# A change to a kernel

A Trainium2 kernel in Tile. Each change is traced through the code before it is run; then its result is given, and at the end why.

## The inputs

From the reference program:

~~~python
D_MODEL = 1024
BATCH = 1
SEQ = 512
DEPTH = 1
GRID_W = 64
CTX_LEN = 256
CHUNK = 64
HG_HEADS = 8
HG_DK = 128
HG_DV = 128
HG_WIDTH = HG_HEADS * HG_DK
MA_INNER = 2 * D_MODEL
MA_HEAD_DIM = 64
MA_HEADS = MA_INNER // MA_HEAD_DIM
MA_GROUPS = 8
MA_STATE = 128
MA_CONV = 5
MA_XB = MA_INNER + MA_GROUPS * MA_STATE
MA_XBC = MA_XB + MA_GROUPS * MA_STATE
PEER_HEADS = 8
PEER_NKEYS = 128
PEER_EXPERTS = PEER_NKEYS * PEER_NKEYS
PEER_TOPK = 16
PEER_DKEY = 256
PEER_BLOCK = 128
DN_ALPHA = (2.0 * DEPTH) ** 0.25
DN_BETA = (8.0 * DEPTH) ** -0.25
LN_EPS = 1e-6
STATE_SIZES = (HG_WIDTH, HG_WIDTH, HG_WIDTH, MA_XB, MA_HEADS, MA_HEADS)
READ_SIZES = (HG_WIDTH, HG_WIDTH, MA_GROUPS * MA_STATE, MA_INNER, D_MODEL, D_MODEL)
STATE_DIM = sum(STATE_SIZES)
IN_DIM = STATE_DIM + sum(READ_SIZES)
kernel_name = 'hybrid_hgrn2_ssd_peer_dit_block'
_first_inputs = setup_inputs
_narrow_inputs = setup_inputs
~~~

The reference program's inputs, by name, type and shape:

~~~text
x: float32 [1, 512, 1024]
c: float32 [1, 1024]
ctx: float32 [1, 256, 1024]
c_ctx: float32 [1024]
w_ada: float32 [1, 1024, 6144]
b_ada: float32 [1, 6144]
w_in: float32 [1, 1024, 13376]
hg_lb_logits: float32 [2, 2, 1024]
hg_norm_w: float32 [1, 128]
ma_conv_w: float32 [1, 4096, 5]
ma_conv_b: float32 [1, 4096]
ma_dt_bias: float32 [1, 2, 32]
ma_a_log: float32 [1, 2, 32]
ma_d: float32 [1, 32]
ma_norm_w: float32 [1, 2048]
w_branch_a: float32 [1, 1024, 1024]
w_branch_b: float32 [1, 2048, 1024]
w_out: float32 [1, 1024, 1024]
ln1_g: float32 [1, 1024]
ln1_b: float32 [1, 1024]
peer_wq: float32 [1, 1024, 2048]
peer_subkeys: float32 [1, 8, 2, 128, 128]
peer_u: float32 [1, 16384, 1024]
peer_v: float32 [1, 16384, 1024]
ln2_g: float32 [1, 1024]
ln2_b: float32 [1, 1024]
~~~

## The kernel

This version passes the check below. Parts that the changes do not touch are left out, as marked.

~~~python
import itertools
import math
from contextlib import ExitStack
import numpy as np
import concourse.bass as bass
import concourse.tile as tile
from concourse import mybir
F32 = mybir.dt.float32
F32R = mybir.dt.float32r
BF = mybir.dt.bfloat16
U8 = mybir.dt.uint8
I32 = mybir.dt.int32
# ... lines 13 to 18 left out
P = 128
D = 1024
KD = 8
T = 512
TT = 4
TC = 256
TA = T + TC
HEADS = 8
GROUPS = 8
EPS = 1e-6
ALPHA = 2.0 ** 0.25
EARLY = 9
NB = 1
HPLAN = ("b", "s", "s", "ss", "s", "ss", "s", "ss")
# ... lines 33 to 39 stand in the diff
    cols = []
    for h in range(HEADS):
        cols += [O_FF + h * P, O_FB + h * P, O_IV + h * P, O_Q + h * P, O_OG + h * P]
    for g in range(GROUPS):
# ... lines 44 to 47 left out
def constants():
    i = np.arange(P)
    a = i[:, None]
    b = i[None, :]
    f = np.float32
    cst = [np.eye(P), a <= b, a >= b, a > b, a < b, np.ones((P, P)), np.broadcast_to(i.astype(f)[None, :], (P, P))]
    return np.ascontiguousarray(np.concatenate([np.asarray(x).astype(f) for x in cst], 1))
C_ID, C_LE, C_GE, C_GT, C_LT, C_ONE, C_IOTA = range(7)
class K:
# ... lines 57 to 59 left out
    def pool(self, name, bufs=1, space=None):
# ... lines 61 to 65 left out
    def setup(self):
        nc, a = self.nc, self.a
        self.cp = self.pool("consts")
        self.st = nc.gpsimd
        self.wp = self.pool("weights")
        self.dram = self.pool("dram", space=DRAM)
        self.pp_cm = self.tc.tile_pool(name="psum", bufs=1, space=PSUM)
        self.pp = self.pp_cm.__enter__()
        cst = self.cp.tile([P, 7, P], F32, name="cst")
# ... lines 75 to 78 left out
        self.ones_r = self.cp.tile([P, P], F32R, name="ones_r")
        nc.vector.tensor_copy(self.ones_r, self.ones)
        self.eps = self.cp.tile([P, 1], F32, name="eps")
# ... lines 82 to 84 left out
    def split(self, hi, lo, src):
        nc = self.nc
        return (nc.scalar.activation(hi, src, AF.Copy),
                nc.vector.tensor_tensor(lo, src, hi.bitcast(F32), op=ALU.subtract))
    def weights(self, src):
        return self.weights_split(*self.weights_load(src))
    def weights_load(self, src):
        w = self.wp.tile([P, KD, P], F32, name="w_raw", bufs=3)
        return w, self.nc.sync.dma_start(w, src)
    def weights_split(self, w, ld):
        wh = self.wp.tile([P, KD, P], F32R, name="w_hi", bufs=2)
        wl = self.wp.tile([P, KD, P], F32R, name="w_lo", bufs=2)
        self.w_ins = (ld,) + self.split(wh, wl, w)
        return wh, wl
    def mm3(self, ps, wts, xh, xl, sl, first=True, last=True, ks=range(KD)):
        nc = self.nc
        wh, wl = wts
        for k in ks:
            h, l = (xh[k][:, sl], xl[k][:, sl]) if isinstance(xh, list) else (xh[:, k, sl], xl[:, k, sl])
            nc.tensor.matmul(ps, lhsT=wh[:, k], rhs=h, start=first and k == ks[0], stop=False)
            nc.tensor.matmul(ps, lhsT=wh[:, k], rhs=l, start=False, stop=False)
            nc.tensor.matmul(ps, lhsT=wl[:, k], rhs=h, start=False, stop=last and k == ks[-1])
    def ada_setup(self):
        nc, a, cp = self.nc, self.a, self.cp
        cc = cp.tile([P, 2, KD], F32, name="cc")
        nc.sync.dma_start(cc, a["cc"])
        nc.scalar.activation(cc, cc, AF.Silu)
        self.cl = cp.tile([P, KD, 32], F32, name="cl")
        for i in range(2):
            nc.vector.tensor_copy(self.cl[:, :, 16 * i:16 * i + 16], cc[:, i].unsqueeze(2).to_broadcast([P, KD, 16]))
        self.bada = cp.tile([P, 48], F32, name="bada")
# ... lines 116 to 120 left out
    def ada_cols(self, blk, row):
        nc = self.nc
        tp = self.ps().rearrange("p (a b c d) -> p a b c d", a=4, b=4, c=2)
        for q in range(4):
            nc.tensor.transpose(tp[:, q].rearrange("p a b c -> p (a b c)"), row[:, q * P:(q + 1) * P], self.ident)
        md = self.cp.tile([P, 2, 4, 4], F32, name=f"mod{blk}")
# ... lines 127 to 130 left out
    def ada_rest(self):
        nc, a = self.nc, self.a
        for blk in (1, 2):
# ... lines 134 to 136 left out
                    w = self.wp.tile([P, D], F32, name="w_raw", bufs=3)
# ... lines 138 to 140 left out
            row = self.cp.tile([P, 512], F32, name=f"ada_row{blk}")
# ... lines 142 to 159 left out
    def ps(self, tag="wk", bufs=6):
        return self.pp.tile([P, 512], F32, name=tag, bufs=bufs)
# ... lines 162 to 167 left out
        for sl in (slice(0, T), slice(T, TA))[:2 if with_ctx else 1]:
            pt = self.ps("mm", 2)[:, :sl.stop - sl.start]
            self.mm3(pt, wts, self.uh, self.ul, sl)
            yield pt
    def tmp(self):
        return self.tpool.tile([P, T], F32, name="tmp", bufs=7)
    def silu_ps(self, dst, ps, n=T):
# ... lines 175 to 177 left out
        nc.scalar.activation(h, ps, AF.Copy, scale=0.5)
        nc.scalar.activation(t, ps, AF.Tanh, scale=0.5)
# ... lines 180 to 192 left out
        nc.scalar.activation(r, ps, AF.Ln, bias=self.eps, scale=1.0 / n)
        nc.scalar.activation(r, r, AF.Exp, scale=-0.5)
        return r
    def hgrn(self):
        nc, a = self.nc, self.a
        with self.tc.tile_pool(name="o", bufs=1, side="right", reuse_waits="tile") as op:
# ... lines 199 to 210 left out
                pa = self.ps("mm", 2)
# ... lines 212 to 215 left out
    def hgrn_heads(self):
        nc, a = self.nc, self.a
        with self.tc.tile_pool(name="hg", bufs=1, reuse_waits="tile") as hp:
# ... lines 219 to 231 left out
            nc.scalar.activation(e, e, AF.Exp)
# ... lines 233 to 239 left out
            cur, before = {}, iter(())
            for _ in self.hgrn_inputs(hp, 0, fm, fa, cur):
                pass
            for h in range(HEADS):
                nxt = {}
                scan = self.hgrn_scan(hp, h, mask, hw, cur)
                if h + 1 < HEADS:
                    plan = zip(HPLAN, self.hgrn_inputs(hp, h + 1, fm, fa, nxt))
                else:
                    self.dt_proj()
                    plan = zip(HLAST, self.gate_b)
                for steps, _ in plan:
                    for c in steps:
                        next(before if c == "b" else scan, None)
                cur, before = nxt, scan
            for _ in before:
                pass
    def hgrn_inputs(self, hp, h, fm, fa, res):
        nc = self.nc
        V, A = nc.vector, nc.scalar
        mul = ALU.mult
        F = hp.tile([P, 2, TA], F32, name="hg_F", bufs=2)
        Kk = hp.tile([P, 2, TA], F32, name="hg_K", bufs=2)
        for d in range(2):
            for n, p in enumerate(self.proj(5 * h + d, True)):
                A.activation(F[:, d, :TC] if n else F[:, d, TC:], p, AF.Tanh, scale=0.5)
                if n == 0:
                    yield
            V.tensor_scalar(F[:, d], F[:, d], fm[:, d, h:h + 1], fa[:, d, h:h + 1], op0=mul, op1=ALU.add)
            V.tensor_scalar(Kk[:, d], F[:, d], -1.0, 1.0, op0=mul, op1=ALU.add)
            yield
        vT = hp.tile([P, TA], F32, name="hg_vT")
        for n, p in enumerate(self.proj(5 * h + 2, True)):
            A.activation(vT[:, :TC] if n else vT[:, TC:], p, AF.Copy)
            if n == 0:
                yield
        v = hp.tile([P, 6, P], F32, name="hg_v", bufs=2)
        for i0, n in ((0, 2), (2, 4)):
# ... lines 278 to 280 left out
            A.activation(v[:, i0:i0 + n], tp[:, :n], AF.Copy)
        yield
# ... lines 283 to 289 left out
    def hgrn_scan(self, hp, h, mask, hw, inputs):
        nc = self.nc
        V, A = nc.vector, nc.scalar
        mul = ALU.mult
# ... lines 294 to 301 left out
        ps = self.ps().rearrange("p (a b) -> p a b", b=P)
# ... lines 303 to 308 left out
        cur, off = F, 0
        for lv in range(9):
# ... lines 311 to 356 left out
            cur, off = nxt, off + nb // 2
# ... lines 358 to 366 left out
        sp = self.ps().rearrange("p (a b) -> p a b", b=P)
# ... lines 368 to 382 left out
        o = self.tmp()
        V.tensor_tensor(o, po, r, op=mul)
        V.scalar_tensor_tensor(o, o, hw, sog, op0=mul, op1=mul)
        self.split(self.oh[h], self.ol[h], o)
    def dt_proj(self):
# ... lines 388 to 390 left out
        w = self.wp.tile([P, KD, 64], F32, name="w_raw", bufs=3)
        nc.sync.dma_start(w, a["w_dt"])
        wh = self.wp.tile([P, KD, 64], F32R, name="w_hi", bufs=2)
        wl = self.wp.tile([P, KD, 64], F32R, name="w_lo", bufs=2)
        self.split(wh, wl, w)
        pt, pc = self.ps("mm", 2)[:64], self.ps("mm", 2)[:64, :TC]
        self.mm3(pt, (wh, wl), self.uh, self.ul, slice(0, T))
        self.mm3(pc, (wh, wl), self.uh, self.ul, slice(T, TA))
# ... lines 399 to 401 left out
        nc.scalar.activation(x[:, :TC], pc, AF.Identity, bias=self.dt_col[:, 0:1])
    def dt_stage(self):
        nc, a = self.nc, self.a
        V, A = nc.vector, nc.scalar
        mul, add = ALU.mult, ALU.add
        sc = self.tpool.tile
        self.wgt = sc([P, 6, 64], F32, name="wgt")
        self.est = sc([P, 5, 2, 32], F32, name="est")
        self.b_scr = self.dram.tile([2, 64, T], F32R, name="b_scr")
        self.l_hl = [sc([64, T], F32R, name=f"l_hl{i}") for i in range(2)]
        with self.tc.tile_pool(name="dt", bufs=1, reuse_waits="tile") as dp:
            col, x = self.dt_col, self.dt_x
            ea = dp.tile([64, 1], F32, name="dt_a")
            A.activation(ea, col[:, 1:2], AF.Exp)
            def t_(nm, dt=F32):
                return dp.tile([64, TA], dt, name="dt_" + nm)
            e, s, y, dt, dA = t_("e"), t_("s"), t_("y"), t_("dt"), t_("dA")
            A.activation(e, x, AF.Abs)
            A.activation(e, e, AF.Exp, scale=-1.0)
# ... lines 421 to 437 left out
            dtt = dp.tile([P, 6, 64], F32, name="dt_tok")
            dAt = [dp.tile([P, 6, 64], F32, name=f"dA_tok{d}") for d in range(2)]
            for src in (dt, dA):
# ... lines 441 to 443 left out
                if src is dt:
                    A.activation(dtt, tp, AF.Copy)
                else:
                    for d in range(2):
                        V.memset(dAt[d], 0.0)
                        A.activation(dAt[d].rearrange("p c (g d h) -> p (c g) d h", d=2, h=4)[:, :, d],
                                     tp.rearrange("p c (g d h) -> p (c g) d h", d=2, h=4)[:, :, d], AF.Copy)
# ... lines 451 to 455 left out
            A.activation(l.rearrange("p (c t) -> p c t", t=P), lp, AF.Copy)
            self.split(self.l_hl[0], self.l_hl[1], l)
            bias = s[:, :T]
            V.tensor_tensor(bias, lnd[:, TC:], l, op=ALU.subtract)
            b_hl = [dp.tile([64, T], F32R, name=f"b_hl{i}") for i in range(2)]
            self.split(b_hl[0], b_hl[1], bias)
            for i in range(2):
                self.dma_r(self.b_scr[i], b_hl[i])
            wp_ = self.ps()[:, :384].rearrange("p (c n) -> p c n", n=64)
            for c in range(6):
                for d in range(2):
                    nc.tensor.matmul(wp_[:, c], lhsT=self.cst[:, (C_GT, C_LT)[d]], rhs=dAt[d][:, c], start=d == 0, stop=d == 1)
            A.activation(self.wgt, wp_, AF.Exp)
            V.tensor_tensor(self.wgt, self.wgt, dtt, op=mul)
            tp = self.ps()[:, :384]
            for d in range(2):
                nc.tensor.matmul(tp, lhsT=self.ones, rhs=dAt[d].rearrange("p c n -> p (c n)"), start=d == 0, stop=d == 1)
            tp = tp.rearrange("p (c g d h) -> p c g d h", c=6, g=8, d=2)
            A.activation(self.est[:, :, 0].rearrange("p c (g h) -> p c g h", h=4), tp[:, :5, :, 0], AF.Exp)
            for st, c in enumerate((1, 0, 5, 4, 3)):
                A.activation(self.est[:, st, 1].rearrange("p (g h) -> p g h", h=4), tp[:, c, :, 1], AF.Exp)
            self.dump("dt", dt)
            self.dump("wgt", self.wgt)
    def ssd(self):
        nc, a = self.nc, self.a
        V = nc.vector
        with self.tc.tile_pool(name="ssd", bufs=1, reuse_waits="tile") as sp:
            cw = sp.tile([P, 32, 6], F32, name="cw")
            nc.sync.dma_start(cw, a["conv"])
            V.tensor_scalar(cw, cw, 0.5, None, op0=ALU.mult)
            nw = sp.tile([P, 2, 16], F32, name="ma_nw")
            nc.sync.dma_start(nw, a["ma_cols"])
            LH = [sp.tile([24, 8, P], F32R, name=f"LH{i}") for i in range(2)]
            RH = [sp.tile([24, T], F32R, name=f"RH{i}") for i in range(2)]
            ES = sp.tile([24, 4, P], F32R, name="ES")
            for q in range(4):
                st = self.tmp()[:24]
                nc.sync.dma_start(st, a["ssd_sel"][:, q * T:(q + 1) * T])
                if q < 2:
                    dst = [LH[i][:, 4 * q:4 * q + 4].rearrange("p a b -> p (a b)") for i in range(2)]
                else:
# ... lines 497 to 506 stand in the diff
                V.memset(pads[i], 0.0)
                V.memset(padc[i], 0.0)
            self.yz = self.dram.tile([16, P, T], F32, name="yz_scr")
            cnt = [0]
            def conv(idx, ch, dst, with_ctx):
# ... lines 512 to 514 left out
                for n, p in enumerate(self.proj(idx, with_ctx)):
                    tok = n == 0
                    if tok:
                        nc.scalar.activation(pd[:, :, 2:10].rearrange("p w r -> p r w"),
                                             p.rearrange("p (r w) -> p r w", r=8), AF.Copy)
                    else:
                        nc.scalar.activation(pcx[:, 2:2 + TC], p, AF.Copy)
# ... lines 522 to 525 left out
                    ac = part(self.tmp())
# ... lines 527 to 529 left out
                    th = part(self.tmp())
                    nc.scalar.activation(th, ac, AF.Tanh)
                    V.scalar_tensor_tensor(part(dst[:, -T:] if tok else dst), th, 1.0, ac, op0=ALU.add, op1=ALU.mult)
                    yield
            gates = itertools.chain(self.gates_a(), self.gate_b)
            cur, before = {}, iter(())
            for _ in self.ssd_inputs(sp, 0, conv, cur):
# ... lines 537 to 543 stand in the diff
                    plan = zip(LAST, gates)
                for steps, _ in plan:
                    for c in steps:
                        next(before if c == "b" else scan, None)
                cur, before = nxt, scan
            for _ in before:
                pass
        self.yz_cm = self.tc.tile_pool(name="yz", bufs=1, side="right", reuse_waits="tile")
        yzp = self.yz_cm.__enter__()
        self.yzt = [[yzp.tile([P, KD, T], F32R, name=f"yz{i}{j}") for j in range(2)] for i in range(2)]
        def load_yz(k):
            w = self.wp.tile([P, 2, T], F32, name="w_raw", bufs=3)
            nc.sync.dma_start(w, self.yz[k:k + 2].rearrange("k p t -> p k t"))
            self.split(*(y[k // 8][:, k % 8:k % 8 + 2] for y in self.yzt), w)
        k = 0
        for _ in gates:
# ... lines 560 to 565 left out
    def gates_a(self):
        nc = self.nc
        for j in range(8):
            y = self.tmp()
            nc.sync.dma_start(y, self.ya[j])
            t = self.tmp()
            nc.scalar.activation(t, next(self.proj(88 + 2 * j, False)), AF.Tanh, scale=0.5)
            nc.vector.scalar_tensor_tensor(t, t, 1.0, y, op0=ALU.add, op1=ALU.mult)
            self.st.dma_start(self.gab[0, j], t)
            yield
    def gates_b(self):
        for j in range(8):
            t = self.tmp()
            self.nc.scalar.activation(t, next(self.proj(89 + 2 * j, False)), AF.Tanh, scale=0.5)
            self.st.dma_start(self.gab[1, j], t)
            yield
    def ssd_inputs(self, sp, g, conv, res):
        nc = self.nc
        V, A = nc.vector, nc.scalar
        mul, add = ALU.mult, ALU.add
        base = 40 + 6 * g
        xs = []
        for j in range(2):
            xs.append(sp.tile([P, TA], F32, name="xs", bufs=4))
            yield from conv(base + j, 2 * g + j, xs[j], True)
        B = sp.tile([P, TA], F32, name="Bc", bufs=2)
        yield from conv(base + 2, 16 + g, B, True)
        C = sp.tile([P, T], F32, name="Cc", bufs=2)
        z = []
        res.update(xs=xs, B=B, C=C, z=z)
        yield from conv(base + 3, 24 + g, C, False)
        for j in range(2):
            pz = next(self.proj(base + 4 + j, False))
            zz = sp.tile([P, T], F32, name="z", bufs=4)
            h, t = self.tmp(), self.tmp()
            pv = pz.rearrange("p (r w) -> p r w", r=8)
            A.activation(h.rearrange("p (w r) -> p r w", r=8), pv, AF.Copy, scale=0.5)
            A.activation(t.rearrange("p (w r) -> p r w", r=8), pv, AF.Tanh, scale=0.5)
# ... lines 604 to 610 stand in the diff
        xs, B, C, z = (inputs[k] for k in ("xs", "B", "C", "z"))
        for i in range(2):
            self.dma_r(RH[8 * i:8 * i + 8], self.l_hl[i][8 * g:8 * g + 8])
            self.dma_r(LH[16 + 4 * i:20 + 4 * i], self.b_scr[i, 8 * g:8 * g + 8].rearrange("p (c s) -> c p s", s=P))
        xt = sp.tile([P, 6, 256], F32, name="x_tok")
        for j in range(2):
            for i0, n in ((0, 2), (2, 4)):
# ... lines 618 to 620 left out
                A.activation(xt[:, i0:i0 + n, j * P:(j + 1) * P], tp[:, :n], AF.Copy)
        bt = sp.tile([P, 6, P], F32, name="B_tok")
        for i0, n in ((0, 2), (2, 4)):
# ... lines 624 to 626 left out
            A.activation(bt[:, i0:i0 + n], tp[:, :n], AF.Copy)
        yield
        xw = [sp.tile([P, 6, 256], F32, name=f"xw{d}") for d in range(2)]
        for d, c0, c1 in ((0, 0, 2), (1, 0, 2), (0, 2, 5), (1, 3, 6)):
            w = self.wgt[:, c0:c1, 8 * g + 4 * d:8 * g + 4 * d + 4].unsqueeze(3).to_broadcast([P, c1 - c0, 4, 64])
            V.tensor_tensor(xw[d][:, c0:c1].rearrange("p c (h n) -> p c h n", n=64),
                            xt[:, c0:c1].rearrange("p c (h n) -> p c h n", n=64), w, op=mul)
        hs = sp.tile([P, 5, 2, 256], F32, name="h_st")
        for st in range(5):
            ps = self.ps().rearrange("p (a b) -> p a b", b=256)
            for d, c in ((0, st), (1, (1, 0, 5, 4, 3)[st])):
                nc.tensor.matmul(ps[:, d], lhsT=bt[:, c], rhs=xw[d][:, c], start=True, stop=True)
            if st == 0:
                A.activation(hs[:, 0], ps, AF.Copy)
            else:
                w = self.est[:, st, :, 4 * g:4 * g + 4].unsqueeze(3).to_broadcast([P, 2, 4, 64])
                V.tensor_tensor(hs[:, st].rearrange("p d (h n) -> p d h n", n=64),
                                hs[:, st - 1].rearrange("p d (h n) -> p d h n", n=64), w, op=mul)
                V.tensor_tensor(hs[:, st], hs[:, st], ps, op=add)
        yield
        cbp = self.ps().rearrange("p (a b) -> p a b", b=P)
# ... lines 648 to 671 stand in the diff
        for j in range(2):
            if j:
                Ms = scores(j)
            yield
            yi = self.ps()
            for c in range(4):
                for hh in range(2):
# ... lines 679 to 684 stand in the diff
                nc.tensor.matmul(pe, lhsT=ES[:, 2 * d + j], rhs=RH, start=True, stop=True)
                E = self.tmp()
                A.activation(E, pe, AF.Exp)
                pi = self.ps()
                for c in range(4):
                    nc.tensor.matmul(pi[:, c * P:(c + 1) * P],
                                     lhsT=hs[:, 1 + (3 - c if d else c), d, j * P:(j + 1) * P],
# ... lines 692 to 697 stand in the diff
            V.scalar_tensor_tensor(y, xs[j][:, TC:], nw[:, 1, 2 * g + j:2 * g + j + 1], td[0], op0=mul, op1=add)
            if g == 0 and j == 0:
                self.dump("y0", y)
            V.tensor_tensor(z[j], y, z[j], op=mul)
            ys.append(z[j])
            yield
        sq = [self.tmp() for _ in ys]
# ... lines 705 to 708 left out
        yield
        r = self.rstd_ps(next(sums), 256)
        for j in range(2):
            i = 2 * g + j
            V.scalar_tensor_tensor(ys[j], ys[j], nw[:, 0, i:i + 1], r, op0=mul, op1=mul)
            self.st.dma_start(self.yz[i], ys[j])
            if "yz" in self.dbg:
                nc.sync.dma_start(self.dbg["yz"][i], ys[j])
    def merge(self):
        nc, a, tc = self.nc, self.a, self.tc
        V, A = nc.vector, nc.scalar
        mul, add, sub = ALU.mult, ALU.add, ALU.subtract
        self.tp_cm.__exit__(None, None, None)
        with ExitStack() as rs:
            gm = rs.enter_context(tc.tile_pool(name="gm", bufs=1, reuse_waits="tile"))
            g_t = gm.tile([P, D], F32, name="g_row")
            self.gate_row(2, g_t)
            self.g2 = self.dram.tile([P, D], F32, name="g2_scr")
# ... lines 727 to 735 left out
                    w = self.wp.tile([P, 4, 256], F32, name="w_raw", bufs=3)
# ... lines 737 to 740 left out
                pb = self.ps("mm", 2)
# ... lines 742 to 758 left out
            po = rs.enter_context(tc.tile_pool(name="post", bufs=1, side="right", reuse_waits="tile"))
            wo.append([po.tile([P, KD, 256], F32R, name=f"wo{i}") for i in range(2)])
            load_wo(3)
            row = {}
            for nm in ("ln1_g", "ln1_b"):
                row[nm] = po.tile([P, D], F32, name=nm)
                nc.sync.dma_start(row[nm], a[nm].to_broadcast([P, D]))
            self.x1 = self.dram.tile([TT, P, D], F32, name="x1_scr")
            xs, zs = [], []
            for i in range(TT):
                xs.append(po.tile([P, D], F32, name="x_in", bufs=4))
                nc.sync.dma_start(xs[i], a["x"][i * P:(i + 1) * P])
                A.activation(xs[i], xs[i], AF.Copy, scale=ALPHA)
            def out_proj(i, qs):
                for q in qs:
                    ps = self.ps("mm", 2)[:, :256]
# ... lines 775 to 778 left out
                    sl = slice(q * 256, (q + 1) * 256)
                    t = po.tile([P, 256], F32, name="g_mix", bufs=2)
                    V.tensor_tensor(t, ps, self.g1[:, sl], op=mul)
                    nc.gpsimd.tensor_tensor(xs[i][:, sl], xs[i][:, sl], t, op=add)
            self.acts = self.dram.tile([P, P, T], F32, name="act_scr")
            def tail(*tiles):
                z = [xs[i] for i in tiles]
                self.norm(po, [(x, x) for x in z], row["ln1_g"], row["ln1_b"])
                xn = [po.tile([P, D], F32, name="xn", bufs=2) for _ in z]
                self.norm(po, list(zip(z, xn)))
                for n, i in enumerate(tiles):
                    self.st.dma_start(self.x1[i], z[n])
                    if "x1" in self.dbg:
                        nc.sync.dma_start(self.dbg["x1"][i], z[n])
                    self.modulated_T(po, xn[n], self.uh, self.ul, self.sc2, self.sh2, slice(i * P, (i + 1) * P))
# ... lines 794 to 797 left out
            for i in (2, 3):
                out_proj(i, (0,))
            out_proj(2, (1, 2, 3))
            tail(0)
            out_proj(3, (1, 2, 3))
            tail(1)
            for e in range(EARLY):
                self.u_tile(e, slice(0, 256), gt()[:, :256])
            with tc.issue_after(self.n_ins[1].ins):
                tail(2, 3)
            self.dump("u2h", self.uh.bitcast(F32))
            self.dump("u2l", self.ul.bitcast(F32))
    def u_tile(self, e, sl, act):
        wts = self.weights(self.a["u"][e])
        ps = self.ps("mm", 2)[:, sl]
        self.mm3(ps, wts, self.uh, self.ul, sl)
        self.nc.scalar.activation(act, ps, AF.Gelu)
        self.st.dma_start(self.acts[e, :, sl], act)
    def route(self, pp, iT):
        nc, a = self.nc, self.a
        V, A = nc.vector, nc.scalar
        mul, add = ALU.mult, ALU.add
        sk = pp.tile([P, 16, P], F32, name="subk")
        nc.sync.dma_start(sk, a["subk"])
        s = [pp.tile([P, 16, P], F32, name=f"s{i}") for i in range(TT)]
        for n in range(16):
            wts = self.weights(a["wq"][n])
            pq = self.ps("mm", 2)
            self.mm3(pq, wts, self.uh, self.ul, slice(0, T))
            q = pp.tile([P, T], F32, name="q", bufs=2)
            A.activation(q, pq, AF.Copy)
            pc = self.ps().rearrange("p (a b) -> p a b", b=P)
            for i in range(TT):
                nc.tensor.matmul(pc[:, i], lhsT=q[:, i * P:(i + 1) * P], rhs=sk[:, n], start=True, stop=True)
            for i in range(TT):
                A.activation(s[i][:, n], pc[:, i], AF.Copy)
# ... lines 834 to 840 stand in the diff
            V.match_replace(src, val[:, :8], src, -3.0e38)
            V.max(val[:, 8:], src)
            V.max_index(idx[:, 8:], val[:, 8:], src)
        yield
        for i in range(TT):
            v = pp.tile([P, 8, 2, 16], F32, name="tk_v", bufs=2)
            ix = pp.tile([P, 8, 2, 16], U32, name="tk_i", bufs=2)
            for n in range(16):
                top16(s[i][:, n], v[:, n // 2, n % 2], ix[:, n // 2, n % 2])
                if n % 3 == 2:
                    yield
            xf = pp.tile([P, 8, 2, 16], F32, name="tk_f", bufs=2)
            V.tensor_copy(xf, ix)
            cand = big()
            V.tensor_tensor(cand.rearrange("p h (a b) -> p h a b", b=16), v[:, :, 0].unsqueeze(3).to_broadcast([P, 8, 16, 16]),
                            v[:, :, 1].unsqueeze(2).to_broadcast([P, 8, 16, 16]), op=add)
            tv = pp.tile([P, 8, 16], F32, name="tk_tv", bufs=2)
            pos = pp.tile([P, 8, 16], U32, name="tk_pos", bufs=2)
            for h in range(8):
                top16(cand[:, h], tv[:, h], pos[:, h])
                if h % 2 == 1:
                    yield
            top, tv = tv, pp.tile([P, 8, 16], F32, name="tk_e", bufs=2)
            V.tensor_tensor(tv, top, top[:, :, 0:1].to_broadcast([P, 8, 16]), op=ALU.subtract)
            A.activation(tv, tv, AF.Exp)
# ... lines 866 to 870 left out
            for j in range(2):
# ... lines 872 to 884 left out
                sel = pp.tile([P, 8, 16], F32, name="tk_sel", bufs=4)
# ... lines 886 to 905 left out
    def gates(self, gp, iT):
        nc = self.nc
        V, A = nc.vector, nc.scalar
# ... lines 909 to 911 left out
        for i in range(TT):
            stage = gp.tile([P, P, P], F32, name="stage")
            for t0 in range(0, P, 8):
# ... lines 915 to 925 left out
                for b in range(2):
# ... lines 927 to 932 left out
                    A.activation(stage[:, :, t1:t1 + 4].rearrange("p i t -> p t i"), ps, AF.Copy)
                yield
            for q in range(4):
                self.st.dma_start(self.G[i, :, 32 * q:32 * q + 32], stage[:, 32 * q:32 * q + 32])
    def peer(self):
        nc, a, tc = self.nc, self.a, self.tc
        V, A = nc.vector, nc.scalar
        self.G = self.dram.tile([TT, P, P, P], F32, name="G_scr")
        acts = self.acts
        vo = self.pool("v_ops")
        with tc.tile_pool(name="peer", bufs=1, reuse_waits="tile") as cp:
            iT = [cp.tile([P, T], BF, name=f"iT{j}") for j in range(5)]
# ... lines 945 to 951 stand in the diff
                    yield
            us = u_stage()
            with tc.tile_pool(name="route", bufs=1, reuse_waits="tile") as pp:
                rt = self.route(pp, iT)
                next(rt)
                for _ in rt:
                    next(us)
            with tc.tile_pool(name="gates", bufs=1, reuse_waits="tile") as gp:
                for n, _ in enumerate(self.gates(gp, iT)):
                    if n % 2:
                        next(us)
                for _ in us:
                    pass
        self.pp_cm.__exit__(None, None, None)
        mul, add, sub = ALU.mult, ALU.add, ALU.subtract
# ... lines 967 to 989 stand in the diff
                    n = e - P + NT
                    if n < 6:
                        vh, vl = (x.rearrange("p a b -> p (a b)")[:, n * D:(n + 1) * D].rearrange("p (a b) -> p a b", b=P)
                                  for x in (self.uh, self.ul))
                    else:
                        vh, vl = (vp.tile([P, KD, P], F32R, name=f"v_late{i}{n}") for i in range(2))
                    self.split(vh, vl, w)
                else:
                    vh, vl = self.weights(a["v"][e])
                return wh, wl, vh.rearrange("p a b -> p (a b)"), vl.rearrange("p a b -> p (a b)")
            def accum(e, i, wh, wl, vh, vl, js=(0, 1)):
                ts = slice(i * P, (i + 1) * P)
                for n, (w, v) in enumerate(((wh, vh), (wh, vl), (wl, vh))):
# ... lines 1003 to 1005 left out
            for e in range(P - NT):
                with ExitStack() as late:
                    if e < 2:
                        for ins in self.u_ins:
                            late.enter_context(tc.issue_after(ins.ins))
# ... lines 1011 to 1020 stand in the diff
                z = zs[i]
                for j in range(2):
                    for e in range(P - NT, P):
                        accum(e, i, *ops[e - P + NT], (j,))
                    sl = slice(j * 512, (j + 1) * 512)
                    t = vp.tile([P, T], F32, name="g_ffn", bufs=2)
                    V.tensor_tensor(t, acc[i][j], g2[:, sl], op=mul)
                    V.tensor_tensor(z[:, sl], z[:, sl], t, op=add)
                self.norm(vp, [(z, z)], row["ln2_g"], row["ln2_b"], 512)
                for j in range(2):
                    sl = slice(j * 512, (j + 1) * 512)
                    nc.sync.dma_start(self.out[i * P:(i + 1) * P, sl], z[:, sl])
    def norm(self, pool, xs, gain=None, shift=None, chunk=D):
        V = self.nc.vector
        mul, add = ALU.mult, ALU.add
        def col(nm, n=1):
            return [pool.tile([P, n], F32, name=nm, bufs=4) for _ in xs]
        st, mv, r, v, t, nb = col("ln_st", 12), col("ln_mv", 2), col("ln_r"), col("ln_v"), col("ln_t"), col("ln_nb")
        N = range(len(xs))
        parts = [slice(c, c + chunk) for c in range(0, D, chunk)]
# ... lines 1041 to 1087 left out
    def front(self):
        nc, a = self.nc, self.a
        V, A = nc.vector, nc.scalar
# ... lines 1091 to 1094 left out
        self.tp_cm = self.tc.tile_pool(name="tmp", bufs=1, reuse_waits="tile")
# ... lines 1096 to 1099 left out
        with self.tc.tile_pool(name="front", bufs=1, reuse_waits="tile") as fp:
            wv = a["w_ada"][:, :2 * D].rearrange("(k p) (j h c) -> h k p j c", p=P, j=2, h=2)
            xs, ws = [], [[], []]
            def load_x(src):
                xs.append(fp.tile([P, D], F32, name="x_in", bufs=6))
                nc.sync.dma_start(xs[-1], src)
            def load_ada(h):
                for k in range(KD):
                    ws[h].append(fp.tile([P, 2, 512], F32, name="ada_w", bufs=12))
# ... lines 1109 to 1132 left out
            def modulation(h):
                row = fp.tile([P, 256], F32, name="ada_row", bufs=2)
# ... lines 1135 to 1144 left out
            def modulate(h, n):
                sl = (slice(0, T), slice(T, TA))[n]
# ... lines 1147 to 1159 left out
            out = [(self.ps("mm", 2), self.ps()[:, :TC]) for _ in range(2)]
# ... lines 1161 to 1178 left out
def emit(tc, a, out, dbg=None, stop=None, skip=()):
    with ExitStack() as ctx:
        k = K(ctx, tc, a, out, dbg)
        for st in ST:
            if st not in skip:
                getattr(k, st)()
            if st == stop:
                return
def hg_masks():
    s = np.arange(P)[:, None]
    t = np.arange(P)[None, :]
    m = [((s >> (l + 1)) == (t >> (l + 1))) & ((s >> l) != (t >> l)) for l in range(7)]
    return np.ascontiguousarray(np.concatenate(m, 1).astype(np.int32))
def ssd_consts():
    sel = np.zeros((24, 2048), np.float32)
    lh = sel[:, :1024].reshape(24, 8, P)
    rh = sel[:, 1024:1536].reshape(24, 4, P)
    es = sel[:, 1536:].reshape(24, 4, P)
    for hl in range(2):
        for d in range(2):
            for h in range(4):
                row = hl * 8 + d * 4 + h
                lh[row, d * 4 + h] = 1.0
                es[row, d * 2 + h // 2, (h % 2) * 64:(h % 2) * 64 + 64] = 1.0
        for c in range(4):
# ... lines 1204 to 1211 stand in the diff
    return np.ascontiguousarray(np.stack([v[:, :, o:o + n] for o in cols]))
def c_(x):
    return np.ascontiguousarray(x)
def layout(x, c, ctx, c_ctx, w_ada, b_ada, w_in, hg_lb_logits, hg_norm_w,
           ma_conv_w, ma_conv_b, ma_dt_bias, ma_a_log, ma_d, ma_norm_w,
           w_branch_a, w_branch_b, w_out, ln1_g, ln1_b,
           peer_wq, peer_subkeys, peer_u, peer_v, ln2_g, ln2_b):
# ... lines 1219 to 1221 left out
    d["cc"] = c_(np.stack([c[0].reshape(KD, P).T, c_ctx.reshape(KD, P).T], 1))
# ... lines 1223 to 1227 left out
    d["hg_w"] = c_(hg_norm_w.reshape(P, 1))
    d["hg_mask"] = hg_masks()
    rows = np.arange(64).reshape(2, GROUPS, 4).transpose(1, 0, 2).reshape(64)
    d["w_dt"] = c_(blocks(w_in[0], [O_DT], 64)[0][:, :, rows])
# ... lines 1232 to 1238 stand in the diff
    d["w_out"] = c_(blocks(w_out[0], range(0, D, 256), 256).reshape(4, P, 2, 4, 256).transpose(0, 2, 1, 3, 4))
    d["ln1_g"], d["ln1_b"] = c_(ln1_g), c_(ln1_b)
    d["ln2_g"], d["ln2_b"] = c_(ln2_g), c_(ln2_b)
    d["wq"] = blocks(peer_wq[0], range(0, 2 * D, P))
# ... lines 1243 to 1247 left out
def kernel(**inputs):
    import concourse.bacc as bacc
    from concourse.bass_utils import run_bass_kernel_spmd
    arrays = layout(**{k: np.asarray(v) for k, v in inputs.items()})
# ... lines 1252 to 1254 left out
    out = nc.dram_tensor("out", (T, D), F32, kind="ExternalOutput").ap()
# ... lines 1256 to 1258 left out
    return r.results[0]["out"].reshape(1, T, D)
~~~

## The check

Each version is built for the chip and then run in the instruction-level simulator with its race detector on. The run must end, and the outputs must be finite and agree with the reference within bounds. A version can fail by a data race, a semaphore race, a deadlock, NaN or inf, wrong values, a read of memory that it has not written, or a refusal by the build. The simulator fills memory that was never written with NaN and refuses most reads of bytes that still belong to an earlier tile. Tile gives a tile its slot at its first write; tiles of one tag take their slots in the order in which the code first writes them, while other ready work may be reordered; a deadlock over slots is found when the kernel is built. The race detector takes semaphore waits and drains, with what follows from them, as order. Queue order serves between TensorE's matmuls and transposes, except in the row-tile case below; on another engine it does not order a compute instruction's write after an earlier compute instruction's read, whatever the distance. It also counts as data races, when nothing orders them, two engines on one PSUM bank and 32-partition quadrant, reads included; two matmuls from different row tiles of one tiling mode into one bank and quadrant; and two Pool instructions in which different Q7 cores both read or both write the same 16 partitions, the cores being counted from each operand's start partition. A wait on an engine's compute instruction covers its earlier compute instructions. Most reads of SBUF or PSUM bytes last written under another tensor's name are refused, padding included.

## Change 1, to the kernel above

~~~diff
--- before.py
+++ after.py
@@ -33,7 +33,6 @@
 HLAST = ("bss", "sss", "sss", "ss")
 PLAN = ("b", "bs", "s", "", "bs", "", "s", "", "s")
 LAST = ("bs", "bs", "bs", "s", "s", "s")
-NEG = -1e30
 O_FF, O_FB, O_IV, O_XH, O_B, O_DT = 0, 1024, 2048, 3072, 5120, 6144
 O_Q, O_OG, O_C, O_Z, O_GA, O_GB = 6208, 7232, 8256, 9280, 11328, 12352
 def w_in_blocks():
@@ -497,10 +496,10 @@
                     dst = RH if q == 2 else [ES.rearrange("p a b -> p (a b)")]
                 for d in dst:
                     V.tensor_copy(d, st)
-            ng = self.tmp()[:, :3 * P]
-            nc.sync.dma_start(ng, a["neg"])
-            neg = sp.tile([P, 3, P], BF, name="neg")
-            V.tensor_copy(neg.rearrange("p a b -> p (a b)"), ng)
+            ng = self.tmp()[:, :2 * P]
+            nc.sync.dma_start(ng, a["tri"])
+            tri = sp.tile([P, 2, P], BF, name="tri")
+            V.tensor_copy(tri.rearrange("p a b -> p (a b)"), ng)
             pads = [sp.tile([P, 64, 12], F32, name=f"pad{i}") for i in range(2)]
             padc = [sp.tile([P, TC + 4], F32, name=f"padc{i}") for i in range(2)]
             for i in range(2):
@@ -537,7 +536,7 @@
                 pass
             for g in range(GROUPS):
                 nxt = {}
-                scan = self.ssd_group(sp, g, cur, LH[g % 2], RH[g % 2], ES, neg, nw)
+                scan = self.ssd_group(sp, g, cur, LH[g % 2], RH[g % 2], ES, tri, nw)
                 if g + 1 < GROUPS:
                     plan = zip(PLAN, self.ssd_inputs(sp, g + 1, conv, nxt))
                 else:
@@ -604,7 +603,7 @@
             V.scalar_tensor_tensor(zz, t, 1.0, h, op0=add, op1=mul)
             z.append(zz)
             yield
-    def ssd_group(self, sp, g, inputs, LH, RH, ES, neg, nw):
+    def ssd_group(self, sp, g, inputs, LH, RH, ES, tri, nw):
         nc = self.nc
         V, A = nc.vector, nc.scalar
         mul, add = ALU.mult, ALU.add
@@ -648,24 +647,22 @@
         for c in range(4):
             nc.tensor.matmul(cbp[:, c], lhsT=B[:, TC + c * P:TC + (c + 1) * P], rhs=C[:, c * P:(c + 1) * P],
                              start=True, stop=True)
-        cb = sp.tile([P, T], F32, name="CB")
-        A.activation(cb.rearrange("p (a b) -> p a b", b=P), cbp, AF.Copy)
+        cb = [sp.tile([P, 4, P], F32, name=f"CB{d}") for d in range(2)]
+        for d in range(2):
+            V.tensor_tensor(cb[d], cbp, tri[:, d:d + 1].to_broadcast([P, 4, P]), op=mul)
         def scores(j):
             Ms = []
             for hh in range(2):
                 L = []
                 for d in range(2):
                     ps = self.ps()
-                    nc.tensor.matmul(ps, lhsT=LH[:, 4 * d + 2 * j + hh], rhs=RH, start=True, stop=False)
-                    nc.tensor.matmul(ps.rearrange("p (a b) -> p a b", b=P), lhsT=neg[:, 2],
-                                     rhs=neg[:, d:d + 1].to_broadcast([P, 4, P]), start=False, stop=True)
-                    le = sp.tile([P, T], F32, name="Lm", bufs=4)
+                    nc.tensor.matmul(ps, lhsT=LH[:, 4 * d + 2 * j + hh], rhs=RH, start=True, stop=True)
+                    le = sp.tile([P, T], F32, name="Lm", bufs=5)
                     A.activation(le, ps, AF.Exp)
+                    V.scalar_tensor_tensor(le, le, 3e38, cb[d].rearrange("p a b -> p (a b)"), op0=ALU.min, op1=mul)
                     L.append(le)
-                M = sp.tile([P, T], F32, name="Mm", bufs=2)
-                V.tensor_tensor(M, L[0], L[1], op=add)
-                V.tensor_tensor(M, M, cb, op=mul)
-                Ms.append(M)
+                V.tensor_tensor(L[0], L[0], L[1], op=add)
+                Ms.append(L[0])
             return Ms
         Ms = scores(0)
         ys = []
@@ -679,6 +676,7 @@
                     nc.tensor.matmul(yi[64 * hh:64 * hh + 64, c * P:(c + 1) * P],
                                      lhsT=xt[:, 2 + c, (2 * j + hh) * 64:(2 * j + hh) * 64 + 64],
                                      rhs=Ms[hh][:, c * P:(c + 1) * P], start=True, stop=True)
+            yield
             td = []
             for d in range(2):
                 pe = self.ps()
@@ -692,6 +690,8 @@
                                      rhs=C[:, c * P:(c + 1) * P], start=True, stop=True)
                 V.tensor_tensor(E, E, pi, op=mul)
                 td.append(E)
+                if not d:
+                    yield
             V.tensor_tensor(td[0], td[0], td[1], op=add)
             V.tensor_tensor(td[0], td[0], yi, op=add)
             y = self.tmp()
@@ -834,7 +834,7 @@
         iota = pp.tile([P, 16, 16], BF, name="iota16")
         V.tensor_copy(iota, self.cst[:, C_IOTA, :16].unsqueeze(2).to_broadcast([P, 16, 16]))
         def big():
-            return pp.tile([P, 8, 256], F32, name="big", bufs=2)
+            return pp.tile([P, 8, 256], F32, name="big")
         def top16(src, val, idx):
             V.max(val[:, :8], src)
             V.max_index(idx[:, :8], val[:, :8], src)
@@ -945,7 +945,7 @@
             def u_stage():
                 for e in range(P):
                     sl = slice(256 if e < EARLY else 0, T)
-                    act = cp.tile([P, T], F32, name="act", bufs=6)[:, sl]
+                    act = cp.tile([P, T], F32, name="act", bufs=4)[:, sl]
                     self.u_tile(e, sl, act)
                     if e == P - 5:
                         self.u_ins = self.w_ins
@@ -967,23 +967,25 @@
         NT = 8
         with tc.tile_pool(name="vst", bufs=1, reuse_waits="tile") as vp, \
                 tc.tile_pool(name="v_ps", bufs=1, space=PSUM, reuse_waits="tile") as pp:
+            zs = [vp.tile([P, D], F32, name=f"x1_{i}") for i in range(TT)]
             g2 = vp.tile([P, D], F32, name="g2")
-            nc.sync.dma_start(g2, self.g2)
-            row = {}
-            for nm in ("ln2_g", "ln2_b"):
-                row[nm] = vp.tile([P, D], F32, name=nm)
-                nc.sync.dma_start(row[nm], a[nm].to_broadcast([P, D]))
+            row = {nm: vp.tile([P, D], F32, name=nm) for nm in ("ln2_g", "ln2_b")}
             acc = [[pp.tile([P, T], F32, name=f"acc{i}{j}") for j in range(2)] for i in range(TT)]
+            def gated(e):
+                at = vo.tile([P, 2, T], F32, name="at", bufs=2)
+                nc.sync.dma_start(at, acts[e:e + 2].rearrange("e p t -> p e t"))
+                g = vo.tile([P, TT, 2, P], F32, name="g", bufs=2)
+                nc.sync.dma_start(g, self.G[:, :, e:e + 2].rearrange("i p e t -> p i e t"))
+                av = at.rearrange("p e (i t) -> p e i t", t=P)
+                V.tensor_tensor(av, av, g.rearrange("p i e t -> p e i t"), op=mul)
+                return at
             def operands(e):
                 late = e >= P - NT
-                at = vo.tile([P, T], F32, name="at", bufs=2)
-                nc.sync.dma_start(at, acts[e])
-                g = vo.tile([P, TT, P], F32, name="g", bufs=2)
-                nc.sync.dma_start(g, self.G[:, :, e].rearrange("i p t -> p i t"))
-                V.tensor_tensor(at, at, g.rearrange("p i t -> p (i t)"), op=mul)
-                wh = (vp if late else vo).tile([P, T], F32R, name="Wh_l" if late else "Wh", bufs=NT if late else 2)
-                wl = (vp if late else vo).tile([P, T], F32R, name="Wl_l" if late else "Wl", bufs=NT if late else 2)
-                self.split(wh, wl, at)
+                if e % 2 == 0:
+                    self.gated = gated(e)
+                wh, wl = ((vp if late else vo).tile([P, T], F32R, name=nm + "_l" * late, bufs=NT if late else 2)
+                          for nm in ("Wh", "Wl"))
+                self.split(wh, wl, self.gated[:, e % 2])
                 if late:
                     w = self.wp.tile([P, KD, P], F32, name="w_raw", bufs=3)
                     nc.sync.dma_start(w, a["v"][e])
@@ -1011,10 +1013,11 @@
                     op = operands(e)
                 for i in range(TT):
                     accum(e, i, *op)
+            nc.sync.dma_start(g2, self.g2)
+            for nm in row:
+                nc.sync.dma_start(row[nm], a[nm].to_broadcast([P, D]))
             ops = [operands(e) for e in range(P - NT, P)]
-            zs = []
             for i in range(TT):
-                zs.append(vp.tile([P, D], F32, name=f"x1_{i}"))
                 nc.sync.dma_start(zs[i], self.x1[i])
                 A.activation(zs[i], zs[i], AF.Copy, scale=ALPHA)
             for i in range(TT):
@@ -1204,8 +1207,8 @@
             rh[16 + hl * 4 + c, c] = 1.0
     s = np.arange(P)[:, None]
     t = np.arange(P)[None, :]
-    neg = [np.where(s <= t, 0.0, NEG), np.where(s >= t, 0.0, NEG), np.eye(P)]
-    return sel, np.ascontiguousarray(np.concatenate(neg, 1).astype(np.float32))
+    tri = [s <= t, s >= t]
+    return sel, np.ascontiguousarray(np.concatenate(tri, 1).astype(np.float32))
 def blocks(w, cols, n=P):
     k = w.shape[0] // P
     v = w.reshape(k, P, w.shape[1]).transpose(1, 0, 2)
@@ -1232,7 +1235,7 @@
     d["dt_col"] = c_(np.stack([ma_dt_bias[0].reshape(64)[rows], ma_a_log[0].reshape(64)[rows]], 1))
     d["conv"] = c_(np.concatenate([ma_conv_w[0].reshape(32, P, 5), ma_conv_b[0].reshape(32, P, 1)], 2).transpose(1, 0, 2))
     d["ma_cols"] = c_(np.stack([ma_norm_w[0].reshape(16, P).T, np.repeat(ma_d[0], 64).reshape(16, P).T], 1))
-    d["ssd_sel"], d["neg"] = ssd_consts()
+    d["ssd_sel"], d["tri"] = ssd_consts()
     cols = [j * P for j in range(8)]
     d["w_a"] = blocks(w_branch_a[0], cols)
     d["w_b"] = c_(blocks(w_branch_b[0], cols).reshape(8, P, 2, KD, P).transpose(0, 2, 1, 3, 4).reshape(16, P, KD, P))
~~~

### Trace

1. Hunks in order.
- NEG is deleted. PLAN and LAST stand as context lines, unaltered.
- The `neg` tile [P,3,P] BF becomes `tri` [P,2,P] BF, and the argument is renamed at the call and in the def.
- `CB` (one tile, ScalarE) becomes `CB0`/`CB1`, written by VectorE from PSUM. The mask matmul is removed, `Lm` goes from 4 to 5 bufs, `Mm` is gone, and a clamp with multiply is added.
- A `yield` is added after the yi matmuls, and another under `if not d:`.
- `big` goes from 2 bufs to 1; `act` goes from 6 to 4.
- `gated(e)` loads pairs: `at` and `g` become 4 KiB each, 2 bufs. `zs`, `g2` and `row` tiles are created early, and g2/row are loaded after the main loop.
- `ssd_consts` and `layout` produce `tri`.

2. Names. The input is `a["tri"]`, written by `d["ssd_sel"], d["tri"] = ssd_consts()`, of width 256. `ng = self.tmp()[:, :2 * P]` is also 256 wide, and the tile is 2*128. The values 0 and 1 are exact in bf16. The call and the def both pass `tri`. No printed line still uses `neg` or NEG. Consistent.

3. CB write. Is `V.tensor_tensor(cb[d], cbp, tri[:, d:d + 1].to_broadcast([P, 4, P]), op=mul)` legal? It has one PSUM input and one SBUF input. The Trainium skill's PSUM page allows VectorE at most one tensor input from PSUM, and this has exactly one. The output is fp32 in SBUF. cbp is [s, c, t], and tri[:,0] = s<=t is the old d=0 mask. Legal and equal in meaning.

4. Mask by product. For masked entries the exponent is l[t]-l[s]+ln dt with the opposite sign, so it can be large and Exp may give inf. Does inf*0 give NaN? The next instruction computes min(le, 3e38) first and multiplies second, so inf becomes 3e38 and 3e38*0 = 0. Unmasked entries have a falling exponent and stay small. An intermediate inf in `le` is possible, but it is clamped before any product. Then (L0*cb0)+(L1*cb1) equals the old (L0+L1)*cb with masks. The diagonal counts in both directions, as before. The values hold.

5. `Lm` slots. scores(0) writes four tiles. L[1] of each hh is released after its add, while both L[0] live until the yi matmuls. Trips for hh=0: tiles 1, 2. Trips for hh=1: tiles 3, 4. At j=1, tile 5 takes the fifth slot and tile 6 takes one of the released L[1] slots. Tiles 7 and 8 need further ones: the yi(0) matmuls that read tiles 1 and 3 are issued before scores(1), so those free up too. No cycle. Space in `ssd`: CB +2 KiB, Lm +2 KiB, Mm -4 KiB, mask -256 B, so no growth.

6. New yields. `ssd_group` is a generator driven by a fixed schedule: `for steps, _ in plan: for c in steps: next(before if c == "b" else scan, None)`. How many `next` calls does it need?
- Before, the printed yields are: after B_tok (1), after hs (2), j=0 after the scores (3), end of j=0 (4), j=1 after the scores (5), end of j=1 (6), before `r = self.rstd_ps(...)` (7). A generator with 7 yields needs 8 calls to run to its end.
- PLAN = ("b","bs","s","","bs","","s","","s"). Its s count is 0+1+1+0+1+0+1+0+1 = 5, and its b count is 1+1+0+0+1 = 3. Five as `scan` and three as `before` make 8, an exact match.
- zip length: ssd_inputs yields 2+2+2+1 from the convs (with ctx twice, C once) and 2 for z, which is 9. PLAN has 9 entries, so all are consumed.

7. Count after the change. Each j gains one yield after yi and one after d=0, so 2*2 = 4. That makes 11 yields and 12 calls. PLAN still gives 5+3 = 8. Could another line drain the rest? After the plan comes `cur, before = nxt, scan`, which drops the old `before` without running it. `for _ in before: pass` stands after the g loop and drains only the last scan.

8. Run by hand.
- g=0: scan0 gets five calls: bt, hs, scores(0), yi of j=0, d=0 of j=0.
- g=1: before=scan0 gets three calls: the rest of j=0 up to its end yield; scores(1); yi of j=1 up to the new yield. Then `before = scan1` and scan0 is abandoned. Its E terms for j=1, y, sq, rstd and `self.st.dma_start(self.yz[i], ys[j])` are never issued.
- g=4: the same for scan3.
- g=7: LAST = ("bs","bs","bs","s","s","s") gives scan6 only 3 b calls, so it is dropped too. scan7 gets up to 6 s calls and is then drained by the final loop, which finishes it.

So yz[14] and yz[15] are written, and yz[0..13] never are. The store is after the seventh old yield, now the eleventh, hence beyond call 8 in every dropped group.

9. Who reads them? `load_yz(k)` does `nc.sync.dma_start(w, self.yz[k:k + 2].rearrange(...))`. k starts at 0, and its loop is partly unprinted, but `yzt` covers 16 chunks. `self.yz` is a DRAM tile whose only printed writer is that store. The first load reads DRAM that nothing wrote, which the simulator holds as NaN. The build has a writer for the tile (rows 14, 15), so nothing printed stops it earlier.

10. Does the dropped tail cause a slot deadlock? The abandoned yi, xs and z tiles have only issued accessors, so their releases depend on those alone. `tmp` tiles held over the new yields: td[0] in scan and in `before`, well under 7 with conv's two. No cycle is seen.

11. Route `big` at bufs=1: cand's printed readers are the top16 calls; lines 866 to 884 are left out, so other uses cannot be judged. `act` at 4 bufs only limits overlap.

12. `gated`: e=0 loads rows 0 and 1, e=1 reuses them through `self.gated[:, 1]`. The late part starts at P-NT=120, which is even, and e=127 reads index 1 of pair 126. G[:, :, e:e+2] goes to [P,TT,2,P] with matching order. Space: vo +8 KiB, act -4 KiB, big -8 KiB in route; in the gates phase it is +4 KiB against an unprinted total. g2 and row are loaded before use in the final loop; zs is written before `z = zs[i]` is used.

13. Weighing. The certain fault is the mismatch of 12 generator steps against PLAN's 8, which leaves out the yz stores of groups 0 to 6 on every schedule. It should be met first when load_yz reads never-written DRAM. NaN downstream is the same fault seen later. A space refusal in the gates phase cannot be formed from the printed lines. The forecast is a read of unwritten memory.

Verdict before the run: it reads memory that it has not written, or goes out of bounds (chance of passing: 4 in 100).

### Result

The version deadlocked.

~~~text
DeadlockException: Deadlock detected!
Tile x_tok_5922 (needed by I-5926, InstActivation from kernel.py::620) is waiting for a slot of tag 'x_tok' (without tag= or offset=, a tile's tag is its name) of pool 'ssd' (bufs=1); all of that tag's slots are held by x_tok_5421.
Tile mm_6696 (needed by I-6697, InstMatmult from kernel.py::103) is waiting for a slot of tag 'mm' (without tag= or offset=, a tile's tag is its name) of pool 'psum' (bufs=2); all of that tag's slots are held by mm_6579, mm_6654.
Tile w_hi_6779 (needed by I-6781, InstActivation from kernel.py::86) is waiting for a slot of tag 'w_hi' (without tag= or offset=, a tile's tag is its name) of pool 'weights' (bufs=2); all of that tag's slots are held by w_hi_6692, w_hi_6742.
Tile w_raw_7083 (needed by I-7084, InstDMACopy from kernel.py::92) is waiting for a slot of tag 'w_raw' (without tag= or offset=, a tile's tag is its name) of pool 'weights' (bufs=3); all of that tag's slots are held by w_raw_6777, w_raw_6825, w_raw_6975.
If the tiles on a line above must be live at the same time, raise bufs= for their tag or give some of them another tag.
  line 1259, in kernel: with tile.TileContext(nc) as tc:
~~~

## Trying a fix

Steps 6 to 8 found the mismatch: twelve calls, eight planned. Two `b` calls now leave `before` short of its yi(1) matmuls, which read x_tok_5421, when the new scan writes x_tok_5922 (`ssd`, bufs=1). The mm, w_hi and w_raw lines are later work queued up.

~~~diff
--- before.py
+++ after.py
@@ -32,6 +32,6 @@
 HPLAN = ("b", "s", "s", "ss", "s", "ss", "s", "ss")
 HLAST = ("bss", "sss", "sss", "ss")
-PLAN = ("b", "bs", "s", "", "bs", "", "s", "", "s")
-LAST = ("bs", "bs", "bs", "s", "s", "s")
+PLAN = ("bb", "bbs", "s", "", "bs", "s", "s", "s", "s")
+LAST = ("bbs", "bbs", "bs", "ss", "ss", "sss")
 O_FF, O_FB, O_IV, O_XH, O_B, O_DT = 0, 1024, 2048, 3072, 5120, 6144
 O_Q, O_OG, O_C, O_Z, O_GA, O_GB = 6208, 7232, 8256, 9280, 11328, 12352
~~~

`PLAN` now gives seven `s` and five `b` calls, twelve in all, and `LAST` gives the five `b` calls of group 6. yi(1) precedes the next x_tok write, and every yz store is issued. `xs` peaks at four live tiles, its bufs, and td[0] held over the new yields fits the seven `tmp` slots. The remaining risk is `big` with one buffer and the space beside the left-out gates lines. Chance of passing: 80 in 100.

The patched version produced NaN or inf.

~~~text
NonfiniteError: dt.float32@wk_5617_set:[[512, 128], [1, 512]]_acted has 9095 nonfinite elements, 13.87786865234375%
~~~

### A second try, on top of the first

The first fault is gone: no slot deadlock is reported, and one that it hid now shows. The message names a `wk` PSUM tile of 128 by 512 with suffix `_acted` and 9095 nonfinite elements, 13.88 per cent of 65536. Its number 5617 lies just above x_tok_5421 of group 0, so it is likely the `ps` of `scores(0)`. The change removed the `neg` matmul that put -1e30 on masked exponents. There the exponent has the opposite sign, about half the entries are masked, and fp32 overflows above about 88.7. `A.activation(le, ps, AF.Exp)` therefore gives inf and is refused before the 3e38 clamp of the next line, on which step 4 relied. The repair must bound the exponent before Exp. Entries that `tri` keeps stay small, and masked ones become finite times zero.

~~~diff
--- before.py
+++ after.py
@@ -659,6 +659,7 @@
                     nc.tensor.matmul(ps, lhsT=LH[:, 4 * d + 2 * j + hh], rhs=RH, start=True, stop=True)
                     le = sp.tile([P, T], F32, name="Lm", bufs=5)
-                    A.activation(le, ps, AF.Exp)
-                    V.scalar_tensor_tensor(le, le, 3e38, cb[d].rearrange("p a b -> p (a b)"), op0=ALU.min, op1=mul)
+                    V.tensor_scalar(le, ps, 80.0, None, op0=ALU.min)
+                    A.activation(le, le, AF.Exp)
+                    V.tensor_tensor(le, le, cb[d].rearrange("p a b -> p (a b)"), op=mul)
                     L.append(le)
                 V.tensor_tensor(L[0], L[0], L[1], op=add)
~~~

Exp of at most 80 is near 5.5e34, finite in fp32, and its product with a masked `cb` entry is zero. Kept exponents are far below 80, so their values do not change. VectorE reads one PSUM input, and `le` keeps its slot count, so no slot or space is added. The other Exp reads of `wk` tiles are as in the passing kernel. What remains is a later fault in `route`, whose `big` has one buffer, or in the `gates` space. Chance of passing: 85 in 100.

The patched version passed the check.

The run confirms the two repairs together; the patched version was not run on a chip. `PLAN` and `LAST` cure the slot fault and keep both `yield`s; the clamp before Exp gives up the fused clamp and multiply. By the arithmetic of step 4 the second repair changes no final value, since the old clamp already turned inf into 3e38 before the product with zero. It removes the inf that the check refused, and does not mend a wrong output. That the mm, w_hi and w_raw waits are "later work queued up" was not shown. Another place to mend: `cur, before = nxt, scan` still drops any unfinished `before`, in `hgrn_heads` too.

## Why change 1 failed

A new tile of a one-slot tag waits for the old tile's last reader, and tiles of one tag are first written in code order. The link back is `wk`: the old group's `yi` of j=1 stands behind the PSUM tiles of the new group's `hs` matmuls, which need the new `xt`. Before the change, the sixth call issued those readers first. For the second fault the message counts nonfinite elements under a `wk` name that ends in `_acted`. That this is the Exp result of `scores` is inferred, and the run with the clamp before Exp bears it out: for this check a later clamp comes too late. The -1e30 matmul had made masked results zero.

On a chip. The build stops while the instructions are being ordered, so no program exists and nothing reaches a chip.

The trace in hindsight. The forecast was wrong. Step 8 printed the deciding facts: `before` gets "the rest of j=0 up to its end yield; scores(1); yi of j=1". It never placed the new group's `s` calls between them. Step 10 asked about a slot deadlock but looked only at abandoned tails and `tmp`, and closed with "No cycle is seen". Step 9's claim that nothing printed stops the build earlier, and step 13's ranking of a run-time read first, fall with it.

Step 4 saw that Exp may give inf and accepted it because the clamp follows "before any product". The run of the first try refused the activation's result itself.

The count of twelve calls against eight is correct, and the lost `yz` stores were a real fault in the code, though no run reached it. The patched version plans seven `s` and five `b` calls, so it loses no store.

To carry over. When a yield is added to a generator interleaved by a fixed plan, replay both groups' calls in one list. Check, for each tag, that the last reader of the tile whose slot is taken over comes before the new tile's first write, or at least does not stand behind it, through another tag's order (as here) or in any other way. When a mask moves from before Exp to after it and a masked exponent can overflow, bound the exponent first.
